# A change to a kernel

A Trainium2 kernel in raw Bass. Each change is traced through the code before it is run; then its result is given, and at the end why.

## The inputs

From the reference program:

~~~python
D_MODEL = 1024
BATCH = 1
SEQ = 1024
DEPTH = 1
CHUNK = 64
Q_BLOCK = 128
SB_HEAD_DIM = 64
SB_WIDTH = D_MODEL // 2
SB_HEADS = SB_WIDTH // SB_HEAD_DIM
GLA_HEADS = 4
GLA_K_WIDTH = D_MODEL // 4
GLA_V_WIDTH = D_MODEL // 2
GLA_KEY_DIM = GLA_K_WIDTH // GLA_HEADS
GLA_VAL_DIM = GLA_V_WIDTH // GLA_HEADS
GLA_RANK = 16
GLA_GATE_TEMP = 16.0
N_BRANCH = 2
EPS = 1e-6
IN_SPLITS = (SB_WIDTH, SB_WIDTH, SB_WIDTH, SB_WIDTH,
             GLA_K_WIDTH, GLA_K_WIDTH, GLA_V_WIDTH, GLA_V_WIDTH,
             GLA_RANK,
             D_MODEL, D_MODEL)
N_IN = 4 * SB_WIDTH + 2 * GLA_K_WIDTH + 2 * GLA_V_WIDTH + GLA_RANK + N_BRANCH * D_MODEL
kernel_name = "stickbreak_gla_gated_hybrid"
_drawn_inputs = setup_inputs
def setup_inputs(seed: int = 0) -> dict:
    key = jax.random.key(seed)
    ks = jax.random.split(key, 12)
    f32 = jnp.float32
    x = jax.random.normal(ks[0], (BATCH, SEQ, D_MODEL), f32)
    g_pre = 1.0 + 0.02 * jax.random.normal(ks[1], (DEPTH, D_MODEL), f32)
    w_in = jax.random.normal(ks[2], (DEPTH, D_MODEL, N_IN), f32) * D_MODEL ** -0.5
    b_gate = 0.01 * jax.random.normal(ks[3], (DEPTH, N_BRANCH * D_MODEL), f32)
    w_alpha_up = jax.random.normal(ks[4], (DEPTH, GLA_RANK, GLA_K_WIDTH), f32) * GLA_RANK ** -0.5
    b_alpha_up = 0.01 * jax.random.normal(ks[5], (DEPTH, GLA_K_WIDTH), f32)
    g_gla_norm = 1.0 + 0.02 * jax.random.normal(ks[6], (DEPTH, GLA_VAL_DIM), f32)
    w_o_sb = jax.random.normal(ks[7], (DEPTH, SB_WIDTH, D_MODEL), f32) * SB_WIDTH ** -0.5
    w_o_gla = jax.random.normal(ks[8], (DEPTH, GLA_V_WIDTH, D_MODEL), f32) * GLA_V_WIDTH ** -0.5
    w_out = jax.random.normal(ks[9], (DEPTH, D_MODEL, D_MODEL), f32) * D_MODEL ** -0.5
    g_final = 1.0 + 0.02 * jax.random.normal(ks[10], (D_MODEL,), f32)
    return {"x": x, "g_pre": g_pre, "w_in": w_in, "b_gate": b_gate,
            "w_alpha_up": w_alpha_up, "b_alpha_up": b_alpha_up, "g_gla_norm": g_gla_norm,
            "w_o_sb": w_o_sb, "w_o_gla": w_o_gla, "w_out": w_out, "g_final": g_final}
def setup_inputs(seed=0):
    import zlib
    import numpy as np
    out = dict(_drawn_inputs(seed))
    spreads = {}
    factors = {'g_pre': 3.721,
     'b_gate': 28.864,
     'b_alpha_up': 24.25,
     'g_gla_norm': 23.582,
     'g_final': 8.487}
    for name, (base, spread) in spreads.items():
        noise = np.random.default_rng([zlib.crc32(name.encode()), seed]).standard_normal(out[name].shape)
        drawn = base * np.exp(spread * noise) if base else spread * noise
        out[name] = __import__('jax').numpy.asarray(drawn.astype(out[name].dtype))
    for name, factor in factors.items():
        out[name] = (out[name] * factor).astype(out[name].dtype)
    return out
~~~

## The kernel

This version passes the check below. Parts that the changes do not touch are left out, as marked.

~~~python
from contextlib import ExitStack
import concourse.bass as bass
from concourse import mybir
ALU = mybir.AluOpType
ACT = mybir.ActivationFunctionType
F32 = mybir.dt.float32
F32R = mybir.dt.float32r
BF16 = mybir.dt.bfloat16
I32 = mybir.dt.int32
P = 128
HALF = 512
NEG = -1.0e30
EPS = 1e-6
D = 1024
SEQ = 1024
SBW = D // 2
HD = 64
GKW = D // 4
# ... lines 19 to 21 left out
RANK = 16
KT = D // P
ST = SEQ // P
# ... lines 25 to 43 left out
    steps, at = [], 0
# ... lines 45 to 92 left out
NP = 7
# ... lines 94 to 97 left out
OP_STEPS = 9
# ... lines 99 to 101 left out
    numbers, at = {}, 0
# ... lines 103 to 110 left out
TURN = turn_numbers()
ROUNDS = plan_rounds()
RPP = len(ROUNDS)
R0 = 2 * KT
LAST_ROUND = {r[2]: n for n, r in enumerate(ROUNDS) if r[0] == "w"}
def stickbreak_gla_hybrid(nc, x, g_pre, w_in, b_gate, w_alpha_up, b_alpha_up, g_gla_norm,
# ... lines 117 to 123 left out
    with ExitStack() as ctx:
        base = (nc.sbuf_base + 63) // 64 * 64
        K = 1024
        def at(name, kb, shape, dt=F32):
            return nc.alloc_sbuf_tensor_at(name, shape, dt, offset=base + int(kb * K))
# ... lines 129 to 135 left out
        cols = at("cols", 25.5, [P, 27])
        scratch = at("scratch", 25.6875, [P, 1])
        stats = at("stats", 25.75, [P, 64])
        w_up = at("w_up", 27, [P, GKW])
# ... lines 140 to 142 left out
        F = 124
# ... lines 144 to 159 left out
        v_t = at("v_t", F + 48, [P, SEQ])
# ... lines 161 to 187 left out
        mT = at("mT", F + 40, [P, KT, SEQ])
# ... lines 189 to 200 left out
        gates2 = at("gates2", 8, [P, 2, SEQ])
        y_back = at("y_back", 16, [P, 2, SEQ])
# ... lines 203 to 206 left out
        m_hi = [at("m_hi0", F, [P, KT, P], F32R), at("m_hi1", F + 8, [P, KT, P], F32R)]
        m_lo = [at("m_lo0", F + 4, [P, KT, P], F32R), at("m_lo1", F + 12, [P, KT, P], F32R)]
        TW_AT = ((92, 28), (60, 68), (76, 84), (F + 20, F + 32))
        tw = [[at(f"tw{i}_{part}", kb, [P, 4, HALF], F32R) for part, kb in enumerate(pair)]
              for i, pair in enumerate(TW_AT)]
        OUT_AT = (F + 16, F + 28, 0, 4, F, F + 4, F + 8)
        om_hi = [at(f"om_hi{o}", kb, [P, 4, P], F32R) for o, kb in enumerate(OUT_AT)]
        om_lo = [at(f"om_lo{o}", kb + 2, [P, 4, P], F32R) for o, kb in enumerate(OUT_AT)]
        os3 = at("os3", F + 80, [P, 4, P])
        os2 = at("os2", F + 12, [P, 4, P])
        o_sum = at("o_sum", F + 14, [P, HALF])
# ... lines 218 to 231 stand in the diff
        tr = [bank("tr0"), bank("tr1")]
# ... lines 233 to 242 left out
        def sem(name):
            return ctx.enter_context(nc.semaphore(name))
# ... lines 245 to 254 left out
        x_normed = sem("x_normed")
# ... lines 256 to 260 left out
        proj_ready = sem("proj_ready")
# ... lines 262 to 270 left out
        tr_ready = sem("tr_ready")
# ... lines 272 to 277 left out
        up_loaded = sem("up_loaded")
# ... lines 279 to 307 left out
        prod_done = sem("prod_done")
        p1_copied = sem("p1_copied")
        comb = sem("comb")
        sig_a = sem("sig_a")
        sig_b = sem("sig_b")
        m_step = sem("m_step")
        back_loaded = sem("back_loaded")
# ... lines 315 to 317 left out
        mt_hi = sem("mt_hi")
        mt_lo = sem("mt_lo")
        wout_h = sem("wout_h")
        wout_l = sem("wout_l")
        wrow_loaded = [sem("wrow_loaded0"), sem("wrow_loaded1")]
# ... lines 323 to 329 stand in the diff
        om_low = sem("om_low")
# ... lines 331 to 333 left out
        fin_loaded = sem("fin_loaded")
        fin_bc = sem("fin_bc")
# ... lines 336 to 359 left out
        def _(sp):
# ... lines 361 to 375 left out
            sp.dma_start(lr_raw[:, :, :], w_in_v[:, :, COL_LR:COL_LR + RANK]).then_inc(lr_loaded, 16)
# ... lines 377 to 380 left out
            def store_wsum(part, k):
                if part == 0:
                    sp.wait_ge(wsum_hi, 2 * k + 2)
# ... lines 384 to 391 stand in the diff
                for part in (k_hi, k_lo):
# ... lines 393 to 400 left out
            load_wrow(0)
# ... lines 402 to 420 stand in the diff
            for n, col in GLA_COL.items():
# ... lines 422 to 426 left out
            def load_y(n):
                sp.wait_ge(lo_done, n - 1)
                parts = ((0, 0), (0, 1)) if n == 30 else Y_PARTS[n]
                for side, loaded in enumerate((raw_loaded, half_loaded)):
# ... lines 431 to 484 left out
            def store(p, side, done):
                sp.wait_ge(y_done, done)
                sp.dma_start(out_rows[2 * p + side], x_res[:, 2 * (p % 2) + side, :]).then_inc(stored[p % 2], 16)
            sp.wait_ge(wout_l, 3)
# ... lines 489 to 495 stand in the diff
            sp.wait_ge(wout_l, KT)
# ... lines 497 to 513 left out
            sp.wait_ge(y_done, ST)
            sp.dma_start(out_rows[ST - 2][:, HALF:D], x_res[:, 2, HALF:D]).then_inc(stored[1], 16)
# ... lines 516 to 518 left out
        def _(pool):
# ... lines 520 to 522 left out
            pool.wait_ge(const_done, 3)
            pool.affine_select(out=ident_bf[:, :], in_=ident_bf[:, :], compare_op=ALU.not_equal, fill=1.0, base=0,
# ... lines 525 to 539 stand in the diff
                pool.tensor_tensor(ts[:, 1, :], low[:, HALF:D], ts[:, 0, :], ALU.subtract).then_inc(wsum_done, 1)
                pool.wait_ge(wsum_done, 4 * k + 3)
                pool.tensor_tensor(ts[:, 3, :], low[:, 0:HALF], ts[:, 1, :], ALU.subtract).then_inc(wsum_done, 1)
# ... lines 543 to 547 left out
            pool.affine_select(out=mask8[:, :, :], in_=mask8[:, :, :], compare_op=ALU.is_ge, fill=0.0, base=CH,
                               pattern=[[0, ST], [1, CH]], channel_multiplier=-1).then_inc(const_done, 1)
            pool.wait_ge(const_done, 9)
# ... lines 551 to 560 stand in the diff
                if p > 1:
                    pool.wait_ge(om_low, NP * (p - 2) + 6)
                pool.tensor_tensor(os3[:, :, :], o11, o21, ALU.subtract).then_inc(os_ready, 1)
                pool.wait_ge(os_ready, 4 * (p - 1) + 1)
# ... lines 565 to 570 stand in the diff
                pool.wait_ge(om_low, NP * (p - 1) + 1)
                pool.tensor_tensor(o12, o12, os2[:, :, :], ALU.subtract).then_inc(os_ready, 1)
        @block.tensor
        def _(pe):
# ... lines 575 to 577 left out
            def turn_first(t):
                pe.wait_ge(x_normed, t + 1)
# ... lines 580 to 583 left out
            def turn_x(rounds):
                for r in rounds:
                    g, k = r // KT, r % KT
                    pe.wait_ge(tr_free, turn_after(r))
                    for t in range(4):
                        if k == 0:
                            pe.wait_ge(x_normed, 4 * g + t + 1)
                        mm = pe.transpose(x_bank(r)[:, P * t:P * t + P],
                                          x_t[:, 4 * g + t, P * k:P * k + P], ident[:, :])
                    mm.then_inc(tr_ready, 1)
# ... lines 594 to 604 left out
            def first_tile(n, c, h, turns):
                pe.wait_ge(lo_done, n + 1)
                if c >= 2:
                    pe.wait_ge(proj_free, c - 1)
                hi, lo = (w2_hi[:, :, :], w2_lo[:, :, :]) if n == 2 else (w_hi[:, n, :, :], w_lo[:, n, :, :])
                for k in range(KT):
                    turn_x([r for r, at in turns if at == k])
                    pe.wait_ge(tr_free, KT * h + k + 1)
                    for p in range(3):
                        mm = pe.matmul(pj[c % 2][:, :], (lo if p == 2 else hi)[:, k, :],
                                       (h_lo if p == 1 else h_hi)[:, k, HALF * h:HALF * h + HALF],
                                       start=(k == 0 and p == 0), stop=(k == KT - 1 and p == 2))
                mm.then_inc(proj_ready, 1)
            def low_rank(h, k):
                if k == 0:
                    pe.wait_ge(lr_split, 2)
                for part in (h_hi, h_lo):
                    mm = pe.matmul(sc[0:2 * RANK, HALF * h:HALF * h + HALF], w_lr[:, k, :],
# ... lines 623 to 626 left out
            for t in range(4):
                turn_first(t)
# ... lines 629 to 641 stand in the diff
            pe.wait_ge(const_done, 5)
            pe.wait_ge(lr_out, 2)
# ... lines 644 to 901 left out
            TW_OF = {1: 3, 3: 0, 4: 1, 5: 2}
# ... lines 903 to 909 stand in the diff
                if o == 0 and p == 3:
                    pe.wait_ge(pair_step, OP_STEPS)
                if o in READ_BY:
                    pe.wait_ge(pair_step, done + READ_BY[o])
# ... lines 914 to 927 left out
        def _(act):
# ... lines 929 to 934 left out
            def row_norms(tiles):
                for t in tiles:
# ... lines 937 to 942 left out
                    act.activation(stats[:, 8 + t:9 + t], stats[:, t:t + 1], ACT.Sqrt,
                                   bias=stats[:, 63:64], scale=1.0 / D).then_inc(sq_done, 1)
            def h_high(rounds):
                for r in rounds:
                    g, k = r // KT, r % KT
                    act.wait_ge(tr_ready, r + 1)
                    act.activation(h_hi[:, k, HALF * g:HALF * g + HALF], x_bank(r)[:, :], ACT.Copy,
                                   scale=cols[:, k:k + 1]).then_inc(tr_act, 1)
# ... lines 951 to 955 left out
            def stage(dst, c, h, bank):
                act.wait_ge(proj_ready, c + 1)
                act.activation(dst[:, HALF * h:HALF * h + 256], pj[bank][:, 0:256], ACT.Copy).then_inc(proj_act, 1)
            def stack(e, part):
# ... lines 960 to 962 left out
                else:
                    act.activation(k_hi[e][own, :], stage_k[own, :], ACT.Copy).then_inc(stack_hi, 1)
            def stage_whole(dst, c, h):
                act.wait_ge(proj_ready, c + 1)
                act.wait_ge(proj_free, c)
                lo, mid, hi = HALF * h, HALF * h + 256, HALF * h + HALF
                act.activation(dst[:, lo:mid], pj[h][:, 0:256], ACT.Copy).then_inc(proj_act, 1)
                act.activation(dst[:, mid:hi], pj[h][:, 256:HALF], ACT.Copy).then_inc(proj_free, 1)
            def lr_quarters(h):
                act.wait_ge(lr_ready, h + 1)
                act.activation(lr_p[64 * h:64 * h + 2 * RANK, :], sc[0:2 * RANK, HALF * h:HALF * h + 256],
                               ACT.Copy).then_inc(lr_out, 1)
# ... lines 975 to 983 stand in the diff
            row_norms([6])
            act.wait_ge(raw2_loaded, 16)
            act.activation(w2_hi[:, :, :], w2_raw[:, :, :], ACT.Copy).then_inc(hi_done, 1)
# ... lines 987 to 1024 stand in the diff
                act.activation(scratch[:, :], stats[:, 63:64], ACT.Sigmoid)
                for step in range(STEPS):
                    if step < 16:
                        keys = (step % 8 + 1) * P
                        act.wait_ge(scores_ready, 16 * i + step + 1)
                        act.activation(surv[:, step % 2, 0:keys], sc[:, 0:keys], ACT.Sigmoid, scale=-HD ** -0.5)
                        act.activation(beta[:, step % 2, 0:keys], sc[:, 0:keys], ACT.Sigmoid, scale=HD ** -0.5)\
                            .then_inc(sig_done, 1)
                    for n, r in enumerate(ROUNDS):
                        if r[0] == "v" and r[1] == step:
                            act.wait_ge(tr_ready, RPP * i + R0 + n + 1)
# ... lines 1036 to 1106 left out
            def gate_half(g, h):
                act.wait_ge(gate_ready, 2 * g + h + 1)
                act.activation(gate[:, g, HALF * h:HALF * h + HALF], pj[h][:, :], ACT.Sigmoid,
                               bias=cols[:, 8 + 8 * g:9 + 8 * g]).then_inc(gate_free, 1)
            t1, t2 = t12[:, 0, :], t12[:, 1, :]
            for ev in gla_events():
# ... lines 1113 to 1117 left out
                elif kind == "alpha":
                    hp = ev[1]
                    for j in range(4):
                        act.wait_ge(alpha_ready, 4 * hp + j + 1)
                        act.activation(t1[:, 256 * j:256 * j + 256], ring4[j][:, 0:256], ACT.Abs,
                                       bias=cols[:, 24 + hp:25 + hp]).then_inc(alpha_abs, 1)
# ... lines 1124 to 1162 left out
            def wout_high(c):
                e, kk = c // 4, 2 * (c % 4)
                act.wait_ge(wout_loaded[c], 16)
                act.wait_ge(prod_done, NP * (NP - 1) + (4 if e else 2))
                act.activation(wout_hi[e][:, kk:kk + 2, :], wout_raw[c][:, :, :], ACT.Copy).then_inc(wout_h, 1)
# ... lines 1168 to 1174 stand in the diff
                act.wait_ge(half_loaded[n % 2], 16 * ((n - 28) // 2))
                high_part(n, n % 2, loads_of(n), done_sem, done)
# ... lines 1177 to 1223 left out
                copy_y(n, 3)
            def finish_b(v):
# ... lines 1226 to 1231 stand in the diff
                        high_item(0, j)
                high_item(v, 6)
                if v:
                    finish_b(v - 1)
                act.wait_ge(prod_done, NP * v + 1)
                if v:
                    act.wait_ge(m_step, 3 * v - 2)
                act.activation(gates2[:, 0, HALF:SEQ], gate_banks[v % 2][0], ACT.Copy).then_inc(p1_copied, 1)
# ... lines 1240 to 1247 left out
                act.activation(gates2[:, 1, HALF:SEQ], gates2[:, 1, HALF:SEQ], ACT.Sigmoid,
                               bias=cols[:, 17 + v:18 + v]).then_inc(sig_b, 1)
                if v + 1 < NP:
                    high_item(v + 1, 3)
                act.wait_ge(prod_done, NP * v + 5)
                act.activation(gates2[:, 0, 0:HALF], gate_banks[v % 2][0], ACT.Sigmoid,
                               bias=cols[:, 9 + v:10 + v]).then_inc(sig_a, 1)
# ... lines 1255 to 1259 left out
                act.wait_ge(comb, 5 * v + 4)
                act.activation(gates2[:, 0, HALF:SEQ], gates2[:, 0, HALF:SEQ], ACT.Sigmoid,
# ... lines 1262 to 1268 stand in the diff
            act.activation(m_hi[1][:, :, :], mT[:, :, P:2 * P], ACT.Copy).then_inc(mt_hi, 1)
            wout_high(6)
            wout_high(7)
            def out_source(p, o):
                a, b = slice(2 * P * p, 2 * P * p + P), slice(2 * P * p + P, 2 * P * p + 2 * P)
                return (mT[:, 0:4, a], mT[:, 0:4, b], mT[:, 4:KT, a], mT[:, 4:KT, b], os2[:, :, :], os3[:, :, :],
                        mT[:, 0:4, a])[o]
            def high_out(p, o):
# ... lines 1277 to 1285 stand in the diff
                    act.wait_ge(out_prod, NP * (p - 2) + o + 1)
                if o >= 3:
                    act.wait_ge(os_ready, 4 * (p - 1) + (2, 3, 1, 4)[o - 3])
                act.activation(om_hi[o][:, :, :], out_source(p, o), ACT.Copy).then_inc(om_high, 1)
            def square(n, row):
# ... lines 1291 to 1293 left out
                act.activation(stats[:, 50 + n % 2:51 + n % 2], stats[:, 48 + n % 2:49 + n % 2], ACT.Sqrt,
                               bias=stats[:, 63:64], scale=1.0 / D).then_inc(ss5, 1)
            def copy_u2(p):
                act.wait_ge(out_prod, NP * (p - 1) + 5)
                act.wait_ge(pair_step, OP_STEPS * (p - 1))
# ... lines 1299 to 1304 stand in the diff
            act.wait_ge(o5_free, 4)
# ... lines 1306 to 1308 left out
            for p in range(1, 3):
                row, done = 2 * (p % 2), OP_STEPS * (p - 1)
# ... lines 1311 to 1320 left out
            done, ss = 2 * OP_STEPS, 12
# ... lines 1322 to 1343 left out
        def _(dve):
# ... lines 1345 to 1370 left out
            def h_low(rounds):
                for r in rounds:
                    g, k = r // KT, r % KT
                    hs = slice(HALF * g, HALF * g + HALF)
                    dve.wait_ge(tr_act, r + 1)
                    dve.scalar_tensor_tensor(out=h_lo[:, k, hs], in0=x_bank(r)[:, :], scalar=cols[:, k:k + 1],
                                             in1=h_hi[:, k, hs].bitcast(F32), op0=ALU.mult, op1=ALU.subtract)\
                        .then_inc(tr_free, 1)
            def stage(dst, c, h, bank):
                dve.wait_ge(proj_act, c + 1)
                dve.tensor_copy(dst[:, HALF * h + 256:HALF * h + HALF], pj[bank][:, 256:HALF]).then_inc(proj_free, 1)
            def stack(e, part, done):
                own, other = slice(HD * e, HD * e + HD), slice(HD * (1 - e), HD * (1 - e) + HD)
                dve.wait_ge(stack_hi, done + 1)
                if part == 0:
                    dve.tensor_tensor(q_st[e][other, :], stage_q[own, :], q_st[e][own, :].bitcast(F32),
                                      ALU.subtract).then_inc(stack_ready, 1)
                else:
                    dve.tensor_tensor(k_lo[e][own, :], stage_k[own, :], k_hi[e][own, :].bitcast(F32),
                                      ALU.subtract).then_inc(stack_ready, 1)
            def lr_quarters(h):
                dve.wait_ge(lr_out, 2 * h + 1)
                dve.tensor_copy(lr_p[64 * h + 2 * RANK:64 * h + 4 * RANK, :],
                                sc[0:2 * RANK, HALF * h + 256:HALF * h + HALF]).then_inc(lr_out, 1)
            norm_rows(range(3))
            dve.wait_ge(vec_turned, 1)
            dve.tensor_copy(cols[:, :], pj[0][:, 0:27]).then_inc(cols_ready, 1)
# ... lines 1398 to 1406 stand in the diff
                              ALU.subtract).then_inc(lr_split, 1)
            norm_rows([6])
            dve.wait_ge(hi_done, 3)
            dve.tensor_tensor(w2_lo[:, :, :], w2_raw[:, :, :], w2_hi[:, :, :].bitcast(F32),
                              ALU.subtract).then_inc(lo_done, 1)
# ... lines 1412 to 1447 stand in the diff
                for step in range(STEPS):
                    if step < 16:
# ... lines 1450 to 1452 left out
                        dve.tensor_tensor_scan(s[:, ::-1], s[:, ::-1], s[:, ::-1], 1.0, ALU.mult, ALU.bypass)\
                            .then_inc(scan_done, 1)
                        dve.wait_ge(scan_done, 16 * i + step + 1)
                        dve.tensor_tensor(beta[:, step % 2, 0:keys], beta[:, step % 2, 0:keys],
                                          surv[:, step % 2, 1:keys + 1], ALU.mult).then_inc(w_ready, 1)
# ... lines 1458 to 1532 left out
            for ev in gla_events():
# ... lines 1534 to 1617 left out
                elif kind == "out":
                    hp, r = ev[1:]
                    n, e, half = R3 + TURN[ev], r // 2, r % 2
                    hs = slice(HALF * half, HALF * half + HALF)
# ... lines 1622 to 1633 left out
            for h in range(2):
                hs = slice(HALF * h, HALF * h + HALF)
# ... lines 1636 to 1699 left out
            def wout_low(c):
                e, kk = c // 4, 2 * (c % 4)
                dve.wait_ge(wout_h, c + 1)
                dve.wait_ge(prod_done, NP * (NP - 1) + (6 if e else 3))
                dve.tensor_tensor(wout_lo[e][:, kk:kk + 2, :], wout_raw[c][:, :, :],
                                  wout_hi[e][:, kk:kk + 2, :].bitcast(F32), ALU.subtract).then_inc(wout_l, 1)
# ... lines 1706 to 1721 left out
            s_a, s_b = gates2[:, 0, :], gates2[:, 1, :]
            s_a2, s_b1, s_b2 = gates2[:, 0, HALF:SEQ], gates2[:, 1, 0:HALF], gates2[:, 1, HALF:SEQ]
            def last_block(v):
                dve.wait_ge(prod_done, NP * v + 7)
                dve.tensor_tensor(s_b1, s_b1, gate_banks[v % 2][3], ALU.add).then_inc(comb, 1)
# ... lines 1727 to 1732 left out
            for v in range(NP):
                banks = gate_banks[v % 2]
# ... lines 1735 to 1760 left out
                dve.wait_ge(prod_done, NP * v + 4)
                dve.wait_ge(comb, 5 * v + 2)
                dve.tensor_tensor(s_b2, s_b2, banks[3], ALU.add).then_inc(comb, 1)
# ... lines 1764 to 1766 left out
                else:
                    wout_low(1)
                    wout_low(2)
                    wout_low(3)
                dve.wait_ge(prod_done, NP * v + 6)
# ... lines 1772 to 1792 stand in the diff
                dve.wait_ge(o5_ready, c + 1)
                dve.tensor_tensor(x_res[:, t, es], ring4[c], x_res[:, t, es], ALU.add).then_inc(o5_free, 1)
            def out_source(p, o):
                a, b = slice(2 * P * p, 2 * P * p + P), slice(2 * P * p + P, 2 * P * p + 2 * P)
                return (mT[:, 0:4, a], mT[:, 0:4, b], mT[:, 4:KT, a], mT[:, 4:KT, b], os2[:, :, :], os3[:, :, :],
                        mT[:, 0:4, a])[o]
            def low_out(p, o, nth):
                dve.wait_ge(om_high, NP * (p - 1) + nth + 1)
                dve.tensor_tensor(om_lo[o][:, :, :], out_source(p, o), om_hi[o][:, :, :].bitcast(F32), ALU.subtract)\
                    .then_inc(om_low, 1)
            def norm_row(n, row):
                dve.wait_ge(ss5, 2 * n + 2)
                if n >= 2:
                    dve.wait_ge(y_done, n - 1)
                dve.reciprocal(stats[:, 52 + n % 2:53 + n % 2], stats[:, 50 + n % 2:51 + n % 2]).then_inc(rstd5, 1)
                dve.wait_ge(rstd5, n + 1)
# ... lines 1809 to 1819 stand in the diff
                low_out(1, o, o)
# ... lines 1821 to 1824 left out
            row_sum(3)
# ... lines 1826 to 1834 stand in the diff
                lo, hi = slice(0, HALF), slice(HALF, D)
                xa1, xa2, xb1, xb2 = (x_res[:, row, lo], x_res[:, row, hi], x_res[:, row + 1, lo], x_res[:, row + 1, hi])
                def gather(prods, step, out, in0, in1, op, after):
                    dve.wait_ge(out_prod, NP * (p - 1) + prods)
                    if after:
                        dve.wait_ge(pair_step, done + after)
                    dve.tensor_tensor(out, in0, in1, op).then_inc(pair_step, 1)
# ... lines 1842 to 1856 stand in the diff
                    dve.wait_ge(ss5, 13)
                    dve.tensor_scalar(stats[:, 56:57], stats[:, 54:55], 1.0 / D, EPS, ALU.mult, ALU.add)\
                        .then_inc(tail_step, 1)
                    dve.tensor_tensor(xa1, xa1, g_fin[:, 0:HALF], ALU.mult).then_inc(tail_step, 1)
                next_low(3)
                dve.wait_ge(u2_copied, p)
                gather(5, 5, xa2, o_sum[:, :], xa2, ALU.add, 0)
                next_low(4)
                gather(6, 6, o_sum[:, :], o_sum[:, :], banks[3], ALU.add, 5)
# ... lines 1866 to 1898 left out
~~~

## The check

Each version is built for the chip and then run in the instruction-level simulator with its race detector on. The run must end, and the outputs must be finite and agree with the reference within bounds. A version can fail by a data race, a semaphore race, a deadlock, NaN or inf, wrong values, a read of memory that it has not written, or a refusal by the build. The simulator fills memory that was never written with NaN and refuses most reads of bytes that still belong to an earlier tile.

## Change 1, to the kernel above

~~~diff
--- before.py
+++ after.py
@@ -218,14 +218,13 @@
         x_res = at("x_res", 8, [P, 4, D])
         g_fin = at("g_fin", F + 72, [P, D])
         junk5 = at("junk5", F + 76, [P, D])
-        g_fin_row = at("g_fin_row", 4, [1, D])
+        g_fin_row = at("g_fin_row", F + 76, [1, D])
         y_dram = nc.dram_tensor("y_scratch", (NP, 2, P, SEQ), F32, kind="Internal").ap()
         w_dram = nc.dram_tensor("w_scratch", (2, 4, P, 4, HALF), F32, kind="Internal").ap()
         wrow = [at("wrow0", 104, [P, 2, D]), at("wrow1", 112, [P, 2, D])]
-        wsum = [at(f"wsum{k}", kb, [P, 4, HALF]) for k, kb in enumerate((F + 52, F + 68.125, F + 16, F + 52))]
-        wsum_h = [at(f"wsum_h{k}", kb, [P, 4, HALF], F32R) for k, kb in enumerate((F + 8, F + 40, F + 8, 108))]
-        wsum_l = [at(f"wsum_l{k}", kb, [P, 4, HALF], F32R)
-                  for k, kb in enumerate((F + 52, F + 68.125, F + 16, 100))]
+        wsum = [at("wsum0", F + 52, [P, 4, HALF]), at("wsum1", F + 68.125, [P, 4, HALF])]
+        wsum_h = [at("wsum_h0", F + 8, [P, 4, HALF], F32R), at("wsum_h1", F + 40, [P, 4, HALF], F32R)]
+        wsum_l = [at("wsum_l0", F + 52, [P, 4, HALF], F32R), at("wsum_l1", F + 68.125, [P, 4, HALF], F32R)]
         def bank(name, n=1):
             return ctx.enter_context(nc.psum_tensor(name, [P, n * HALF], F32))
         pj = [bank("pj0"), bank("pj1")]
@@ -323,7 +322,7 @@
         wsum_done = sem("wsum_done")
         wsum_hi = sem("wsum_hi")
         wsum_lo = sem("wsum_lo")
-        wsum_stored = [sem(f"wsum_stored{n}") for n in range(5)]
+        wsum_stored = [sem(f"wsum_stored{n}") for n in range(2 * 4)]
         tw_loaded = [sem(f"tw_loaded{n}") for n in range(4)]
         os_ready = sem("os_ready")
         om_high = sem("om_high")
@@ -384,8 +383,8 @@
                 else:
                     sp.wait_ge(wsum_lo, 2 * k + 2)
                 sp.dma_start(w_dram[part, :, :, k, :].rearrange("t p c -> p t c"),
-                             (wsum_l if part else wsum_h)[k][:, :, :].bitcast(F32))\
-                    .then_inc(wsum_stored[4 if k == 3 and part else k], 16)
+                             (wsum_l if part else wsum_h)[k % 2][:, :, :].bitcast(F32))\
+                    .then_inc(wsum_stored[2 * k + part], 16)
             def twin(e, stacks):
                 own, other = slice(HD * e, HD * e + HD), slice(HD * (1 - e), HD * (1 - e) + HD)
                 sp.wait_ge(stack_ready, stacks)
@@ -402,19 +401,17 @@
             load_wrow(1)
             load(3, COL_Z, 1)
             load(4, COL_Q + P, 0)
-            for c in range(8):
-                sp.dma_start(w_up[RANK * c:RANK * (c + 1), :], w_alpha_up[0]).then_inc(up_loaded, 16)
             load_wrow(2)
             load_wrow(3)
-            for k in range(3):
+            for k in range(4):
                 for part in range(2):
                     store_wsum(part, k)
             twin(0, 2)
             load(5, COL_K + P, 1)
-            for part in range(2):
-                store_wsum(part, 3)
-            for n, stores in enumerate((32, 32, 32, 16, 16)):
-                sp.wait_ge(wsum_stored[n], stores)
+            for c in range(8):
+                sp.dma_start(w_up[RANK * c:RANK * (c + 1), :], w_alpha_up[0]).then_inc(up_loaded, 16)
+            for n in range(2 * 4):
+                sp.wait_ge(wsum_stored[n], 16)
             with sp.Fori(0, PAIRS - 2) as i:
                 feed(i, COL_Q + 2 * P + P * i, COL_K + 2 * P + P * i)
             feed(PAIRS - 2, COL_GQ, COL_GK)
@@ -489,7 +486,7 @@
             sp.dma_start(g_fin_row[0:1, :], g_final.rearrange("(a d) -> a d", a=1)).then_inc(fin_loaded, 16)
             sp.wait_ge(prod_done, NP * NP - 1)
             load_tw(2)
-            sp.wait_ge(m_step, 3 * NP + 2)
+            sp.wait_ge(m_step, 3 * NP + 5)
             load_res(0)
             sp.wait_ge(prod_done, NP * NP)
             load_tw(3)
@@ -525,15 +522,12 @@
                                pattern=[[-1, P]], channel_multiplier=1).then_inc(const_done, 1)
             pool.affine_select(out=mask_neg[:, :], in_=mask_neg[:, :], compare_op=ALU.is_gt, fill=NEG,
                                base=0, pattern=[[-1, P]], channel_multiplier=1).then_inc(const_done, 1)
-            pool.wait_ge(x_normed, ST)
             for k in range(4):
                 top, low = wrow[k % 2][:, 0, :], wrow[k % 2][:, 1, :]
-                ts = wsum[k]
+                ts = wsum[k % 2]
                 pool.wait_ge(wrow_loaded[k % 2], 16 * (k // 2) + 16)
-                if k == 2:
-                    pool.wait_ge(tr_ready, R0)
-                if k == 3:
-                    pool.wait_ge(wsum_stored[0], 32)
+                if k >= 2:
+                    pool.wait_ge(wsum_stored[2 * k - 3], 16)
                 pool.tensor_tensor(ts[:, 0, :], top[:, HALF:D], top[:, 0:HALF], ALU.subtract).then_inc(wsum_done, 1)
                 pool.tensor_tensor(ts[:, 2, :], low[:, HALF:D], top[:, HALF:D], ALU.subtract).then_inc(wsum_done, 1)
                 pool.wait_ge(wsum_done, 4 * k + 1)
@@ -551,10 +545,8 @@
             pool.affine_select(out=mask8[0:CH, :, :], in_=mask8[0:CH, :, :], compare_op=ALU.is_ge, fill=0.0, base=0,
                                pattern=[[0, ST], [1, CH]], channel_multiplier=-1).then_inc(const_done, 1)
             pool.memset(reset[:, 0:SEQ:CH], 0.0).then_inc(const_done, 1)
-            pool.wait_ge(fin_loaded, 16)
-            pool.partition_broadcast(g_fin[:, :], g_fin_row[0:1, :], P).then_inc(fin_bc, 1)
             pool.wait_ge(m_ready, 2)
-            pool.wait_ge(m_step, 3 * NP + 2)
+            pool.wait_ge(m_step, 3 * NP + 5)
             for p in range(1, 4):
                 a, b = slice(2 * P * p, 2 * P * p + P), slice(2 * P * p + P, 2 * P * p + 2 * P)
                 o11, o21, o12, o22 = mT[:, 4:KT, a], mT[:, 4:KT, b], mT[:, 0:4, a], mT[:, 0:4, b]
@@ -565,6 +557,8 @@
                 pool.tensor_tensor(o21, o21, o22, ALU.add).then_inc(os_ready, 1)
                 pool.wait_ge(os_ready, 4 * (p - 1) + 2)
                 if p == 1:
+                    pool.wait_ge(fin_loaded, 16)
+                    pool.partition_broadcast(g_fin[:, :], g_fin_row[0:1, :], P).then_inc(fin_bc, 1)
                     pool.wait_ge(o5_ready, 4)
                 pool.tensor_tensor(os2[:, :, :], o21, o11, ALU.subtract).then_inc(os_ready, 1)
                 pool.wait_ge(os_ready, 4 * (p - 1) + 3)
@@ -629,13 +623,12 @@
             pe.wait_ge(cols_ready, 2)
             first_tile(0, 0, 0, [(7, 3)])
             first_tile(1, 1, 0, [])
+            first_tile(2, 2, 0, [(8, 4), (9, 6)])
             for k in range(KT):
-                turn_x([KT + k] if k < 3 else [])
+                turn_x([10 + k // 3] if k % 3 == 0 else [])
                 low_rank(0, k)
-            first_tile(2, 2, 0, [(11, 0), (12, 2), (13, 4), (14, 6)])
-            turn_x([15])
-            for n in range(2):
-                first_tile(n, 3 + n, 1, [])
+            first_tile(0, 3, 1, [(13, 0), (14, 1), (15, 3)])
+            first_tile(1, 4, 1, [])
             first_tile(2, 5, 1, [])
             for k in range(KT):
                 low_rank(1, k)
@@ -903,7 +896,7 @@
             def out_block(p, o):
                 done = OP_STEPS * (p - 1)
                 if o == 0 and p == 1:
-                    pe.wait_ge(comb, 5 * NP)
+                    pe.wait_ge(comb, 5 * NP + 1)
                     pe.wait_ge(sig_a, 2 * NP)
                 if o == 0 and p == 2:
                     pe.wait_ge(o5_free, 4)
@@ -975,9 +968,8 @@
             row_norms(range(4))
             high_part(0, 0, 1, None, None)
             act.wait_ge(cols_ready, 2)
-            h_high(range(4))
+            h_high(range(KT))
             high_part(1, 1, 1, None, None)
-            h_high(range(4, KT))
             row_norms(range(4, 6))
             act.wait_ge(lr_loaded, 16)
             act.activation(w_lr[:, :, 0:RANK], lr_raw[:, :, :], ACT.Copy).then_inc(lr_split, 1)
@@ -987,38 +979,35 @@
             row_norms([7])
             stage(stage_q, 0, 0, 0)
             stage(stage_k, 1, 0, 1)
-            h_high(range(KT, KT + 3))
             def wsum_high(k, half):
                 hs = slice(2 * half, 2 * half + 2)
                 act.wait_ge(wsum_done, 4 * k + 4)
-                if k == 2:
-                    act.wait_ge(wsum_stored[0], 32)
-                act.activation(wsum_h[k][:, hs, :], wsum[k][:, hs, :], ACT.Copy).then_inc(wsum_hi, 1)
+                if k >= 2:
+                    act.wait_ge(wsum_stored[2 * k - 4], 16)
+                act.activation(wsum_h[k % 2][:, hs, :], wsum[k % 2][:, hs, :], ACT.Copy).then_inc(wsum_hi, 1)
+            for half in range(2):
+                wsum_high(0, half)
+            h_high(range(KT, KT + 2))
+            wsum_high(1, 0)
+            stage(v_t, 2, 0, 0)
+            wsum_high(1, 1)
+            h_high(range(KT + 2, KT + 5))
             lr_quarters(0)
-            h_high([KT + 3])
-            wsum_high(0, 0)
-            h_high([KT + 4])
-            wsum_high(0, 1)
             h_high(range(KT + 5, R0))
-            stage(v_t, 2, 0, 0)
             for half in range(2):
-                wsum_high(1, half)
+                wsum_high(2, half)
             stage(stage_q, 3, 1, 1)
             for half in range(2):
-                wsum_high(2, half)
+                wsum_high(3, half)
             stage(stage_k, 4, 1, 0)
             act.wait_ge(proj_free, 5)
-            act.wait_ge(wsum_stored[1], 32)
             for part in range(2):
                 stack(0, part)
             high_part(3, 1, 2, proj_ready, 5)
-            wsum_high(3, 0)
             stage(v_t, 5, 1, 1)
-            wsum_high(3, 1)
             lr_quarters(1)
-            act.wait_ge(wsum_lo, 8)
-            act.wait_ge(wsum_stored[2], 32)
-            act.wait_ge(wsum_stored[3], 16)
+            for n in range(2 * 4):
+                act.wait_ge(wsum_stored[n], 16)
             def pair(i, last):
                 plan = plan_projection()
                 dsts = [None, stage_q, stage_k, v_t]
@@ -1168,7 +1157,7 @@
             def split_m0(part):
                 ks = slice(1, KT) if part == 0 else slice(0, 1)
                 act.wait_ge(m_ready, 2)
-                act.wait_ge(m_step, 3 * NP + 2 if part else 3 * (NP - 1))
+                act.wait_ge(m_step, 3 * NP if part else 3 * (NP - 1))
                 act.wait_ge(prod_done, NP * (NP - 1) + 2)
                 act.activation(m_hi[0][:, ks, :], mT[:, ks, 0:P], ACT.Copy).then_inc(mt_hi, 1)
             def y_high(n, done_sem, done):
@@ -1226,6 +1215,11 @@
                 act.wait_ge(comb, 5 * v + 5)
                 act.activation(gates2[:, 1, 0:HALF], gates2[:, 1, 0:HALF], ACT.Sigmoid,
                                bias=cols[:, 17 + v:18 + v]).then_inc(sig_b, 1)
+            def finish_part(part, done):
+                ps = slice(256 * part, 256 * part + 256)
+                act.wait_ge(comb, done)
+                act.activation(gates2[:, 1, ps], gates2[:, 1, ps], ACT.Sigmoid,
+                               bias=cols[:, 16 + NP:17 + NP]).then_inc(sig_b, 1)
             for v in range(NP):
                 if v == 0:
                     for j in (2, 3, 4, 5):
@@ -1262,7 +1256,8 @@
                                bias=cols[:, 9 + v:10 + v]).then_inc(sig_a, 1)
                 if v + 1 < NP:
                     high_item(v + 1, 5)
-            finish_b(NP - 1)
+            finish_part(0, 5 * NP)
+            finish_part(1, 5 * NP + 1)
             split_m0(1)
             act.wait_ge(prod_done, NP * (NP - 1) + 4)
             act.wait_ge(wout_l, 4)
@@ -1277,9 +1272,9 @@
                 if p == 1:
                     if o < 3:
                         act.wait_ge(prod_done, NP * NP)
-                        act.wait_ge(m_step, 3 * NP + 2)
+                        act.wait_ge(m_step, 3 * NP + 5)
                     if o == 3:
-                        act.wait_ge(fin_bc, 1)
+                        act.wait_ge(wout_l, 3)
                     if o >= 4:
                         act.wait_ge(o5_ready, 4 if o == 6 else 3)
                 else:
@@ -1299,6 +1294,7 @@
                 act.activation(o_sum[:, :], gate_banks[(p + 1) % 2][1], ACT.Copy).then_inc(u2_copied, 1)
             for o in range(4):
                 high_out(1, o)
+            act.wait_ge(fin_bc, 1)
             act.wait_ge(o5_free, 3)
             square(0, 0)
             high_out(1, 5)
@@ -1398,9 +1394,8 @@
             norm_rows([3])
             dve.wait_ge(cols_ready, 2)
             low_part(0, 0)
-            h_low(range(4))
+            h_low(range(KT))
             low_part(1, 1)
-            h_low(range(4, KT))
             norm_rows(range(4, 6))
             dve.wait_ge(lr_split, 1)
             dve.tensor_tensor(w_lr[:, :, RANK:2 * RANK], lr_raw[:, :, :], w_lr[:, :, 0:RANK].bitcast(F32),
@@ -1412,36 +1407,35 @@
             norm_rows([7])
             stage(stage_q, 0, 0, 0)
             stage(stage_k, 1, 0, 1)
-            h_low(range(KT, KT + 3))
             def wsum_low(k, half):
                 hs = slice(2 * half, 2 * half + 2)
                 dve.wait_ge(wsum_hi, 2 * k + half + 1)
-                dve.tensor_tensor(wsum_l[k][:, hs, :], wsum[k][:, hs, :], wsum_h[k][:, hs, :].bitcast(F32),
+                dve.tensor_tensor(wsum_l[k % 2][:, hs, :], wsum[k % 2][:, hs, :], wsum_h[k % 2][:, hs, :].bitcast(F32),
                                   ALU.subtract).then_inc(wsum_lo, 1)
+            wsum_low(0, 0)
+            h_low(range(KT, KT + 2))
+            wsum_low(0, 1)
+            stage(v_t, 2, 0, 0)
+            wsum_low(1, 0)
+            h_low(range(KT + 2, KT + 5))
             lr_quarters(0)
-            h_low(range(KT + 3, KT + 5))
-            wsum_low(0, 0)
-            h_low([KT + 5])
-            wsum_low(0, 1)
-            h_low(range(KT + 6, R0))
-            stage(v_t, 2, 0, 0)
+            h_low(range(KT + 5, R0))
+            wsum_low(1, 1)
             for half in range(2):
-                wsum_low(1, half)
+                wsum_low(2, half)
             stage(stage_q, 3, 1, 1)
             for half in range(2):
-                wsum_low(2, half)
+                wsum_low(3, half)
             stage(stage_k, 4, 1, 0)
-            dve.wait_ge(wsum_stored[1], 32)
+            dve.wait_ge(wsum_stored[2], 16)
+            dve.wait_ge(wsum_stored[6], 16)
             for part in range(2):
                 stack(0, part, part)
             low_part(3, 1)
             stage(v_t, 5, 1, 1)
-            dve.wait_ge(proj_ready, 6)
-            for half in range(2):
-                wsum_low(3, half)
             lr_quarters(1)
-            dve.wait_ge(wsum_stored[2], 32)
-            dve.wait_ge(wsum_stored[3], 16)
+            for n in range(2 * 4):
+                dve.wait_ge(wsum_stored[n], 16)
             dve.wait_ge(const_done, 1)
             def pair(i, last):
                 plan = plan_projection()
@@ -1772,21 +1766,40 @@
                 dve.tensor_tensor(s_a2, s_b1, banks[2], ALU.add).then_inc(comb, 1)
                 if v + 1 == NP:
                     wout_low(4)
-                dve.wait_ge(sig_a, 2 * v + 2)
-                dve.wait_ge(back_loaded, 32 * v + 32)
-                dve.tensor_tensor(mT[:, KT - 2 - v, :], s_a, y_back[:, 0, :], ALU.mult).then_inc(m_step, 1)
                 if v + 1 < NP:
+                    dve.wait_ge(sig_a, 2 * v + 2)
+                    dve.wait_ge(back_loaded, 32 * v + 32)
+                    dve.tensor_tensor(mT[:, KT - 2 - v, :], s_a, y_back[:, 0, :], ALU.mult).then_inc(m_step, 1)
                     low_item(v + 1, 5)
-                last_block(v)
-            def merge_last(h, done):
-                hs = slice(HALF * h, HALF * h + HALF)
-                dve.wait_ge(sig_b, 2 * NP - h)
-                dve.tensor_tensor(s_b[:, hs], s_b[:, hs], y_back[:, 1, hs], ALU.mult).then_inc(m_step, 1)
-                dve.wait_ge(m_step, 3 * NP - 2 + done)
-                dve.tensor_tensor(mT[:, 0, hs], mT[:, 0, hs], s_b[:, hs], ALU.add).then_inc(m_step, 1)
-            merge_last(1, 1)
-            merge_last(0, 3)
+                    last_block(v)
+            def last_part(part):
+                ps = slice(256 * part, 256 * part + 256)
+                dve.wait_ge(prod_done, NP * NP)
+                dve.tensor_tensor(s_b[:, ps], s_b[:, ps], banks[3][:, ps], ALU.add).then_inc(comb, 1)
+            def merge_a(ts):
+                dve.wait_ge(sig_a, 2 * NP)
+                dve.wait_ge(back_loaded, 32 * NP)
+                dve.tensor_tensor(mT[:, 0, ts], s_a[:, ts], y_back[:, 0, ts], ALU.mult).then_inc(m_step, 1)
+            def merge_part(ts, gates_done, done):
+                dve.wait_ge(sig_b, gates_done)
+                dve.tensor_tensor(s_b[:, ts], s_b[:, ts], y_back[:, 1, ts], ALU.mult).then_inc(m_step, 1)
+                dve.wait_ge(m_step, done)
+                dve.tensor_tensor(mT[:, 0, ts], mT[:, 0, ts], s_b[:, ts], ALU.add).then_inc(m_step, 1)
+            first, second, rest = slice(0, 256), slice(256, HALF), slice(HALF, SEQ)
+            dve.wait_ge(comb, 5 * NP - 1)
+            last_part(0)
+            merge_a(first)
+            last_part(1)
+            merge_part(first, 2 * NP, 3 * NP - 1)
             split_m0(1)
+            dve.wait_ge(mt_hi, 3)
+            dve.tensor_tensor(m_lo[1][:, :, :], mT[:, :, P:2 * P], m_hi[1][:, :, :].bitcast(F32), ALU.subtract)                .then_inc(mt_lo, 1)
+            for c in range(5, KT):
+                wout_low(c)
+            merge_a(slice(256, SEQ))
+            merge_part(second, 2 * NP + 1, 3 * NP + 2)
+            merge_part(rest, 2 * NP + 1, 3 * NP + 4)
+            dve.wait_ge(fin_bc, 1)
             def row_sum(c):
                 t, e = c % 2, 1 - c // 2
                 es = slice(HALF * e, HALF * e + HALF)
@@ -1809,11 +1822,6 @@
                 dve.scalar_tensor_tensor(out=x_res[:, row, :], in0=x_res[:, row, :],
                                          scalar=stats[:, 52 + n % 2:53 + n % 2], in1=g_fin[:, :],
                                          op0=ALU.mult, op1=ALU.mult).then_inc(y_done, 1)
-            dve.wait_ge(mt_hi, 3)
-            dve.tensor_tensor(m_lo[1][:, :, :], mT[:, :, P:2 * P], m_hi[1][:, :, :].bitcast(F32), ALU.subtract)\
-                .then_inc(mt_lo, 1)
-            for c in range(5, KT):
-                wout_low(c)
             dve.wait_ge(xr_loaded[0], 32)
             row_sum(0)
             for o in range(2):
@@ -1826,9 +1834,6 @@
             low_out(1, 4, 5)
             low_out(1, 5, 4)
             low_out(1, 6, 6)
-            dve.wait_ge(fin_bc, 1)
-            norm_row(0, 0)
-            norm_row(1, 1)
             for p in range(1, 4):
                 row, done = 2 * (p % 2), OP_STEPS * (p - 1)
                 banks = gate_banks[(p + 1) % 2]
@@ -1842,15 +1847,19 @@
                 def next_low(o):
                     if p < 3:
                         low_out(p + 1, o, o)
-                if p > 1:
-                    norm_row(2 * p - 2, 2 * ((p - 1) % 2) + 1)
-                    norm_row(2 * p - 1, 2 * ((p - 1) % 2))
                 dve.wait_ge(xr_loaded[p % 2], 32 * (p // 2 + 1))
                 gather(1, 1, xa1, banks[0], xa1, ALU.add, 0)
                 gather(2, 2, xb2, xb2, banks[3], ALU.subtract, 0)
                 next_low(0)
                 next_low(1)
                 gather(3, 3, xa1, banks[1], xa1, ALU.add, 1)
+                if p == 1:
+                    dve.wait_ge(fin_bc, 1)
+                    norm_row(0, 0)
+                    norm_row(1, 1)
+                else:
+                    norm_row(2 * p - 2, 2 * ((p - 1) % 2) + 1)
+                    norm_row(2 * p - 1, 2 * ((p - 1) % 2))
                 next_low(2)
                 gather(4, 4, xb2, banks[2], xb2, ALU.add, 2)
                 if p == 3:
~~~

### Trace

**Step 1. The hunks in order.**
- `g_fin_row` moves from 4 to F+76. The four `wsum`, `wsum_h`, `wsum_l` sets become two, indexed `k % 2`.
- `wsum_stored` becomes eight semaphores, numbered `2 * k + part`.
- SP: all stores precede `twin(0, 2)`, the `w_up` loads come later, and `load_res(0)` waits for `3 * NP + 5`.
- Pool: `x_normed` and `tr_ready` waits go, slot waits change, and the `g_fin` broadcast moves into p = 1.
- PE: new order of turns, low-rank products and tiles. `out_block` waits for `comb` at `5 * NP + 1`.
- ACT: the first phase is reordered, `finish_part` is new, and the waits of `high_out` o = 3 and of `square` change. The wait before `stack` goes.
- DVE: matching reorder, the last merge in three column ranges, and `norm_row` later.

**Step 2. Slots of wsum, by hand.** A set is 4·512·4 = 8192 bytes: wsum0 is F+52..F+60, wsum1 F+68.125..F+76.125, h0 F+8..F+16, h1 F+40..F+48. `wsum_l` lies exactly over `wsum`.
- Pool k = 2 rewrites wsum0. Its last reader is the k = 0, part 1 store, semaphore 1, and `wsum_stored[2 * k - 3]` gives 1. For k = 3 it gives 3.
- ACT k = 2 rewrites h0, read by store semaphore 0, and `2 * k - 4` gives 0. For k = 3 it gives 2.
- DVE's reads of h0 precede its `wsum_lo` increments. The part 1 store waits for `wsum_lo`, and Pool's k = 2 work is behind that store, so `wsum_done` 12 carries the order to ACT.
- Each semaphore gets 16 once, so no two DMAs share a count. The Trainium skill's DMA page asks for a separate semaphore per transfer in flight, and this meets it.

**Step 3. Can this ring of waits lock?** Pool k = 2 needs store 1, hence `wsum_lo` 2. SP must reach the stores first: `load_wrow(2)` and `load_wrow(3)` need at most the Pool work on k = 0 and 1, which waits for no store. DVE supplies `wsum_lo` 2 after `h_low(range(KT, KT + 2))`. Turns 8 and 9 are issued inside `first_tile(2, 2, 0, ...)`, so that is reachable. Tile 2 finishes without v_t, then ACT does `stage(v_t, 2, 0, 0)`. Turns 10, 11, 12 come at low-rank k = 0, 3, 6, and both engines take 10..12 before `lr_quarters(0)`. Turns 13..15 come at k = 0, 1, 3 of tile 3. Its k = 5 needs `tr_free` 14, given by turn 13. No cycle shows. `x_bank` and `turn_after` are in left-out lines, so their bank use is not judged.

**Step 4. Does the early h0 or h1 write strike `x_t`?** The address of `x_t` is left out. h0 is written after `h_high(range(KT))`, thus after turns 0..7. h1 is now written after turn 9 only, where it formerly followed all sixteen. The old wait `tr_ready, R0` before writing F+16 fits a 32 KiB `x_t` at F, whose upper tiles are F+16..F+32. That placement leaves F+40 free. This is an inference and stays partly open.

**Step 5. Stack against the h1 store.** The removed ACT line was `wsum_stored[1], 32`. DVE now waits for semaphores 2 and 6, the two h1 stores, before its `stack`. ACT has only semaphore 2 behind it, through `wsum_high(3, 0)`, then writes `q_st[0]` and `k_hi[0]`. Would either lie in F+40..F+48? Then ACT could overwrite bytes the k = 3, part 0 store is reading, because `act.wait_ge(proj_free, 5)` does not cover that store. DVE alone writes `k_lo`. If F+40..F+48 holds the two `k_lo` buffers, next to `v_t` at F+48, the DVE pair is exactly sufficient. The allocations are left out, so this remains the main doubt.

**Step 6. SP after the stores.** `twin(0, 2)` needs `stack_ready` 2; DVE needs stores 2 and 6, already issued by SP. `store_wsum(1, 3)` needs `wsum_lo` 8, produced before the stack. ACT, DVE and SP each await all eight semaphores before the pair loop, which orders later use of the aliases.

**Step 7. Counts of the last merge.** With NP = 7, `m_step` was 19 after the v = 6 product, so it is now 18 after the loop.
- `merge_a(first)` 19. `merge_part(first)` 20, waits for `3 * NP - 1` = 20, then 21.
- ACT `split_m0(1)` waits for 21 and reads columns 0..127, which are finished. `m_hi[1]` reads 128..255, finished too.
- `merge_a` on 256..1023 gives 22. The second part gives 23, waits for 23, then 24. The rest gives 25, waits for 25, then 26.

`3 * NP + 5` = 26 agrees at Pool, SP and ACT.

**Step 8. `comb` and `sig_b`.** `comb` is 34 before `last_part(0)`, and the explicit wait for `5 * NP - 1` protects the read of `s_b1`. The parts give 35 and 36, matching `finish_part` and the PE wait. `sig_b` stands at 13, then 14 and 15, matching `2 * NP` and `2 * NP + 1`. Bias column 16 + 7 = 23 equals the old 17 + 6. Both reads of `banks[3]` precede PE's reuse.

**Step 9. DVE's moved block.** `mt_hi` 3 needs ACT's `m_hi[1]`, which needs `m_step` 21, `prod_done` 46 and `wout_l` 4. DVE has already done `wout_low(4)`. ACT then issues `wout_high(6)` and `(7)` before any wait on 26, so `wout_low` 5..7 proceeds. No lock.

**Step 10. `g_fin_row` and `fin_bc`.** Pool reaches the broadcast after `m_step` 26 and its own two `os_ready` steps; SP loads the row after `wout_l` 3. DVE waits for `fin_bc` only after producing 26. ACT waits for it before `square`, so `junk5` cannot overwrite the row before it is read. `om_hi[3]` at 4 no longer shares bytes with the row, and `wout_l` 3 retains the old ordering. The earlier occupant of F+76 is left out.

**Step 11. Later `norm_row`.** At p = 1, gathers use rows 2 and 3 while rows 0 and 1 await normalising. At p = 2 the roles swap, and the reload of rows 0 and 1 needs `y_done` 2, reached in p = 1. Rows 2 and 3 are normalised in p = 2 before p = 3 awaits their reload. The SP and ACT order in the left-out lines would have to issue the p = 1 load before the first store; nothing printed contradicts it.

**Step 12. Weighing.** Every printed count agrees. The riskiest access is ACT's stack write beside the k = 3 h1 store; no printed ACT wait closes it, only the placement inferred from DVE's `dve.wait_ge(wsum_stored[6], 16)`. A race there ranks first among failures. The nearest rival is a tail deadlock. The forecast leans narrowly to a pass.

Verdict before the run: it passes the check (chance of passing: 60 in 100).

### Result

The version passed the check.

## Why change 1 passed

A near version failed with a semaphore race:

~~~text
SemaphoreRace: DVE (I-6088) waits for semaphore $203 wsum_stored3 >= 16, which can be met by SP (I-232) (incremented it to 16) and also by SP (I-234) (incremented it to 32): on hardware the wait may pass after either.
~~~

From that version to this one (the hunks that bear on the fault; 12 others are left out):

~~~diff
--- before.py
+++ after.py
@@ -323,5 +323,5 @@
         wsum_hi = sem("wsum_hi")
         wsum_lo = sem("wsum_lo")
-        wsum_stored = [sem(f"wsum_stored{n}") for n in range(4)]
+        wsum_stored = [sem(f"wsum_stored{n}") for n in range(2 * 4)]
         tw_loaded = [sem(f"tw_loaded{n}") for n in range(4)]
         os_ready = sem("os_ready")
@@ -385,5 +385,5 @@
                 sp.dma_start(w_dram[part, :, :, k, :].rearrange("t p c -> p t c"),
                              (wsum_l if part else wsum_h)[k % 2][:, :, :].bitcast(F32))\
-                    .then_inc(wsum_stored[k], 16)
+                    .then_inc(wsum_stored[2 * k + part], 16)
             def twin(e, stacks):
                 own, other = slice(HD * e, HD * e + HD), slice(HD * (1 - e), HD * (1 - e) + HD)
@@ -411,6 +411,6 @@
             for c in range(8):
                 sp.dma_start(w_up[RANK * c:RANK * (c + 1), :], w_alpha_up[0]).then_inc(up_loaded, 16)
-            for k in range(4):
-                sp.wait_ge(wsum_stored[k], 32)
+            for n in range(2 * 4):
+                sp.wait_ge(wsum_stored[n], 16)
             with sp.Fori(0, PAIRS - 2) as i:
                 feed(i, COL_Q + 2 * P + P * i, COL_K + 2 * P + P * i)
@@ -528,5 +528,5 @@
                 pool.wait_ge(wrow_loaded[k % 2], 16 * (k // 2) + 16)
                 if k >= 2:
-                    pool.wait_ge(wsum_stored[k - 2], 32)
+                    pool.wait_ge(wsum_stored[2 * k - 3], 16)
                 pool.tensor_tensor(ts[:, 0, :], top[:, HALF:D], top[:, 0:HALF], ALU.subtract).then_inc(wsum_done, 1)
                 pool.tensor_tensor(ts[:, 2, :], low[:, HALF:D], top[:, HALF:D], ALU.subtract).then_inc(wsum_done, 1)
@@ -984,5 +984,5 @@
                 act.wait_ge(wsum_done, 4 * k + 4)
                 if k >= 2:
-                    act.wait_ge(wsum_stored[k - 2], 32)
+                    act.wait_ge(wsum_stored[2 * k - 4], 16)
                 act.activation(wsum_h[k % 2][:, hs, :], wsum[k % 2][:, hs, :], ACT.Copy).then_inc(wsum_hi, 1)
             for half in range(2):
@@ -1007,6 +1007,6 @@
             stage(v_t, 5, 1, 1)
             lr_quarters(1)
-            act.wait_ge(wsum_stored[2], 32)
-            act.wait_ge(wsum_stored[3], 32)
+            for n in range(2 * 4):
+                act.wait_ge(wsum_stored[n], 16)
             def pair(i, last):
                 plan = plan_projection()
@@ -1422,6 +1428,6 @@
                 wsum_low(3, half)
             stage(stage_k, 4, 1, 0)
-            dve.wait_ge(wsum_stored[1], 32)
-            dve.wait_ge(wsum_stored[3], 16)
+            dve.wait_ge(wsum_stored[2], 16)
+            dve.wait_ge(wsum_stored[6], 16)
             for part in range(2):
                 stack(0, part, part)
@@ -1429,6 +1435,6 @@
             stage(v_t, 5, 1, 1)
             lr_quarters(1)
-            dve.wait_ge(wsum_stored[2], 32)
-            dve.wait_ge(wsum_stored[3], 32)
+            for n in range(2 * 4):
+                dve.wait_ge(wsum_stored[n], 16)
             dve.wait_ge(const_done, 1)
             def pair(i, last):
~~~

The place most easily broken is the wait that falls between the two stores of k = 3, part 0 from `wsum_h` and part 1 from `wsum_l`. DVE waits only for the part 0 stores of k = 1 and k = 3 before `stack`. It does not wait there for part 1 of k = 3.

In the near version both stores used `.then_inc(wsum_stored[k], 16)`, and DVE waited with `dve.wait_ge(wsum_stored[3], 16)`. The message names the two SP increments that can meet it, to 16 and to 32. The differing lines show the cause: 16 did not identify part 0.

Here the store uses `.then_inc(wsum_stored[2 * k + part], 16)`. The part 0 store of k = 3 alone raises `wsum_stored[6]`, once, to 16. Pool's `2 * k - 3` gives 1 and 3, the part 1 stores. ACT's `2 * k - 4` gives 0 and 2, the part 0 stores. Every final wait asks for each semaphore's whole total.

The rule behind the message is that an increment which a wait did not count must be ordered after the wait or after the increments that the wait counted. The Trainium skill's DMA page gives the chip's reason: up to 16 engines each post part of the count, so two transfers in flight on one semaphore can together reach 16 before either has landed.

The kernel before the change was protected by a separate semaphore, `4 if k == 3 and part else k`. Its waits on shared ones asked for the full 32.

The trace in hindsight. Step 2 decided it: "Each semaphore gets 16 once, so no two DMAs share a count" is exactly what separates this version from the near one.

Step 5 has false words: "ACT has only semaphore 2 behind it". `wsum_high(2, half)` also waits for `wsum_stored[0]`; of the two h1 stores, 2 and 6, only 2 is behind it.

Recounting `comb` 34 to 36, `sig_b` 13 to 15 and `m_step` 18 to 26 agrees with steps 7 and 8.

Steps 4 and 5 rested on the unprinted places of `x_t`, `q_st`, `k_hi` and `k_lo`; "DVE alone writes `k_lo`" also leaves out `twin`, whose `dma_start` line is not shown. Step 11 rested on unprinted load and store waits. The pass settles these doubts for the simulator only; the chip was not run.

To carry over. When a change shares or splits completion semaphores among DMA stores, list for each wait every store that can raise that semaphore. A wait for 16 that should mean one store needs a semaphore that no other store in flight raises, unless that store is ordered after the wait or after the increment that the wait counted.
